# A change to a kernel

A Trainium2 kernel in raw Bass for eight cores. Each change is traced through the code before it is run; then its result is given, and at the end why.

## The inputs

From the reference program:

~~~python
D_MODEL = 1024
BATCH = 1
SEQ = 1024
DEPTH = 1
GRID_W = 64
CTX_LEN = 256
N_MLA_HEADS = 8
MLA_Q_RANK = 256
MLA_KV_RANK = 128
MLA_NOPE_DIM = 64
MLA_ROPE_DIM = 32
MLA_QK_DIM = MLA_NOPE_DIM + MLA_ROPE_DIM
MLA_V_DIM = 64
N_GLA_HEADS = 4
GLA_DK = 64
GLA_DV = 128
GLA_GATE_RANK = 16
GLA_GATE_NORM = 16.0
GLA_CHUNK = 64
D_FF = 2816
MACARON_WEIGHT = 0.5
Q_BLOCK = 128
ROPE_BASE = 10000.0
EPS = 1e-6
N_MOD = 9
D_MLA_OUT = N_MLA_HEADS * MLA_V_DIM
D_GLA_OUT = N_GLA_HEADS * GLA_DV
D_MIX = D_MLA_OUT + D_GLA_OUT
IN_SPLITS = (MLA_Q_RANK, MLA_KV_RANK + MLA_ROPE_DIM, N_GLA_HEADS * GLA_DK, N_GLA_HEADS * GLA_DK,
             D_GLA_OUT, D_GLA_OUT, 2 * GLA_GATE_RANK)
D_IN = 256 + 160 + 256 + 256 + 512 + 512 + 32
kernel_name = "hybrid_mla_gla_macaron_dit_block"
_drawn_inputs = setup_inputs
def setup_inputs(seed: int = 0) -> dict:
    key = jax.random.key(seed)
    ks = jax.random.split(key, 24)
    f32 = jnp.float32
    nrm = lambda k, shape, s: jax.random.normal(k, shape, f32) * s
    L, D = DEPTH, D_MODEL
    return {
        "x": nrm(ks[0], (BATCH, SEQ, D), 1.0),
        "c": nrm(ks[1], (BATCH, D), 1.0),
        "ctx": nrm(ks[2], (BATCH, CTX_LEN, D), 1.0),
        "c_ctx": nrm(ks[3], (D,), 1.0),
        "w_ada": nrm(ks[4], (L, D, N_MOD * D), 0.5 * D ** -0.5),
        "b_ada": nrm(ks[5], (L, N_MOD * D), 0.02),
        "norm_pre": 1.0 + nrm(ks[6], (L, 3, D), 0.05),
        "norm_post": 1.0 + nrm(ks[7], (L, 3, D), 0.05),
        "ffn1_w_in": nrm(ks[8], (L, D, 2 * D_FF), D ** -0.5),
        "ffn1_w_out": nrm(ks[9], (L, D_FF, D), D_FF ** -0.5),
        "ffn2_w_in": nrm(ks[10], (L, D, 2 * D_FF), D ** -0.5),
        "ffn2_w_out": nrm(ks[11], (L, D_FF, D), D_FF ** -0.5),
        "w_in": nrm(ks[12], (L, D, D_IN), D ** -0.5),
        "mla_q_norm": 1.0 + nrm(ks[13], (L, MLA_Q_RANK), 0.05),
        "mla_w_qb": nrm(ks[14], (L, MLA_Q_RANK, N_MLA_HEADS * MLA_QK_DIM), MLA_Q_RANK ** -0.5),
        "mla_kv_norm": 1.0 + nrm(ks[15], (L, MLA_KV_RANK), 0.05),
        "mla_w_kvb": nrm(ks[16], (L, MLA_KV_RANK, N_MLA_HEADS * (MLA_NOPE_DIM + MLA_V_DIM)), MLA_KV_RANK ** -0.5),
        "gla_w_a_fwd": nrm(ks[17], (L, GLA_GATE_RANK, N_GLA_HEADS * GLA_DK), GLA_GATE_RANK ** -0.5),
        "gla_b_a_fwd": nrm(ks[18], (L, N_GLA_HEADS * GLA_DK), 0.1),
        "gla_w_a_bwd": nrm(ks[19], (L, GLA_GATE_RANK, N_GLA_HEADS * GLA_DK), GLA_GATE_RANK ** -0.5),
        "gla_b_a_bwd": nrm(ks[20], (L, N_GLA_HEADS * GLA_DK), 0.1),
        "gla_norm": 1.0 + nrm(ks[21], (L, GLA_DV), 0.05),
        "w_out": nrm(ks[22], (L, D_MIX, D), D_MIX ** -0.5),
    }
def setup_inputs(seed=0):
    import zlib
    import numpy as np
    out = dict(_drawn_inputs(seed))
    spreads = {}
    factors = {'norm_post': 2.913,
     'mla_q_norm': 8.0,
     'mla_kv_norm': 8.0,
     'gla_b_a_fwd': 6.474,
     'gla_b_a_bwd': 6.363,
     'gla_norm': 20.797}
    for name, (base, spread) in spreads.items():
        noise = np.random.default_rng([zlib.crc32(name.encode()), seed]).standard_normal(out[name].shape)
        drawn = base * np.exp(spread * noise) if base else spread * noise
        out[name] = __import__('jax').numpy.asarray(drawn.astype(out[name].dtype))
    for name, factor in factors.items():
        out[name] = (out[name] * factor).astype(out[name].dtype)
    return out
~~~

## The kernel

This version passes the check below. Parts that the changes do not touch are left out, as marked.

~~~python
from contextlib import ExitStack
import numpy as np
import concourse.bass as bass
from concourse import mybir
CORES = 8
P = 128
D = 1024
DK = D // P
LAT = 1024
CTX = 256
TOK = LAT + CTX
FF = 2816
FJ = FF // P
HEADS, NOPE, ROPE, VD = 8, 64, 32, 64
QK = NOPE + ROPE
QRANK, KVRANK = 256, 128
GH, GDK, GDV, GRANK = 4, 64, 128, 16
GATES = GH * GDK
# ... lines 19 to 21 left out
BANK = 512
# ... lines 23 to 31 left out
CHUNKS = [(0, 512, 0), (512, 512, 0), (1024, 256, 1)]
# ... lines 33 to 36 left out
def split3(pe, acc, w, x, start, stop):
    pe.matmul(acc, w[0], x[0], start=start, stop=False)
    pe.matmul(acc, w[0], x[1], start=False, stop=False)
    return pe.matmul(acc, w[1], x[0], start=False, stop=stop)
def flat(ap):
    return ap.rearrange("p a b -> p (a b)")
def build(nc, x_t, cond, cond_cols, w_shift, w_ada, b_ada, pre, post, f1_in, f1_out, f2_in, f2_out, w_ks, w_tm, w_ow,
          rope_wa, consts_d, mask_d, gnorm_d, w_qb, w_kvb, w_out, out):
    with ExitStack() as ctx:
        def sem(name):
            return ctx.enter_context(nc.semaphore(name))
# ... lines 48 to 50 left out
        def put(name, shape, dt, at=None):
            size = int(np.prod(shape[1:])) * (1 if dt == U8 else 4)
            at = plan["at"] if at is None else at
            t = nc.alloc_sbuf_tensor_at(name, list(shape), dt, offset=at)
            plan["at"] = at + -(-size // 32) * 32
            assert plan["at"] <= end, (name, plan["at"] - end)
            return t
        bank = ctx.enter_context(nc.psum_tensor("bank", [P, 8, BANK], F32))
        ones = put("ones", [P, P], F32)
# ... lines 60 to 75 left out
        def kb(n):
            return arena + n * 1024
# ... lines 78 to 113 left out
        a_hi = [put(f"a_hi{c}", [P, DK, w], F32R, at=kb((40, 72, 104)[c])) for c, (_, w, _) in enumerate(CHUNKS)]
        a_lo = [put(f"a_lo{c}", [P, DK, w], F32R, at=kb((56, 88, 112)[c])) for c, (_, w, _) in enumerate(CHUNKS)]
# ... lines 116 to 118 left out
        UW = BANK + CTX
# ... lines 120 to 130 left out
        own = put("own", [P, D], F32, at=kb(4))
# ... lines 132 to 145 left out
        tm_raw = put("tm_raw", [P, DK, 3 * GATES], F32, at=kb(120))
        tm_lo = put("tm_lo", [P, DK, 3 * GATES], F32R, at=kb(120))
        assert plan["at"] == kb(144)
        ks_hi = put("ks_hi", [P, DK, 2 * P], F32R, at=kb(172))
# ... lines 150 to 159 stand in the diff
        kv_ring = put("kv_ring", [P, 4, 3 * GATES], F32, at=kb(177))
        zo = put("zo", [P, 4, P], F32, at=kb(153))
        cum = put("cum", [P, 4, P], F32)
# ... lines 163 to 321 left out
            dve.wait_ge(gains_done, 1)
        class Norms:
            def __init__(self, n, room, steps, post_s, pre_s):
# ... lines 325 to 345 stand in the diff
            kind, c = q.steps[n]
            if kind == "post":
# ... lines 348 to 359 stand in the diff
            link(act, "act", act.activation(r, bank[:, norm_bank(q, n), 0:w], ACT.Ln, bias=eps[:, :], scale=1.0 / D))
            act.activation(r, r, ACT.Exp, scale=-0.5).then_inc(q.rooted, 1)
        def norm_high(act, q, c, k):
            _, w, which = CHUNKS[c]
            if k == 0:
                act.wait_ge(gains_done, q.pre_s + 2)
            act.wait_ge(q.scaled, q.steps.index(("pre", c)) * DK + k + 1)
            act.activation(a_hi[c][:, k], q.room.tmp[:, k % 2, 0:w], ACT.Identity,
                           bias=mods[:, 3 * q.pre_s, k, which:which + 1]).then_inc(q.hi, 1)
        def norm_scale(dve, q, n, k):
            kind, c = q.steps[n]
            _, w, which = CHUNKS[c]
            if k == 0:
                dve.wait_ge(q.rooted, n + 1)
# ... lines 374 to 395 left out
        n2 = Norms("n2", room1, [(kind, c) for c in (0, 2, 1) for kind in ("post", "pre")], 0, 1)
        NCH, N2_STEPS = len(CHUNKS), len(n2.steps)
        H = FJ
# ... lines 399 to 410 left out
        s_comb, s_hi_s, s_lo_s, p_mm, p1_s, u_s, silu_s, uo_s, uh_s, ul_s = (
            sem(n) for n in ("s_comb", "s_hi", "s_lo", "p_mm", "p1", "u_add", "silu", "u_done", "u_high", "u_low"))
        u_out = [sem(f"u_out{i}") for i in range(5)]
        def adds_before(n):
            return NU * (n - 1)
# ... lines 416 to 425 left out
        def x_load(sp, q):
# ... lines 427 to 429 left out
            t0 = 0 if q == 0 else BANK
# ... lines 431 to 436 left out
        def n1_split(q, k):
            if q == 1:
                return bc_hi[:, k], bc_lo[:, k]
            hi, lo = (((b_hi[0], b_lo[0]), (b_hi[1], b_lo[1])) if q == 0 else
# ... lines 441 to 459 left out
        def n1_rooted(act, q):
            act.wait_ge(n1_stat, DK * (q + 1))
            r = n1_rstd(q)
            link(act, "act", act.activation(r, n1_bank(q), ACT.Ln, bias=eps[:, :], scale=1.0 / D))
            act.activation(r, r, ACT.Exp, scale=-0.5).then_inc(n1_root, 1)
# ... lines 465 to 474 left out
        def n1_low(dve, q, k):
            dve.wait_ge(b_hi_s, DK * q + k + 1)
            c = int(q == 1)
            hi, lo = n1_split(q, k)
# ... lines 479 to 509 left out
        def w1_load(sp, n):
            pair, half = divmod(n, 2)
            if n == 1:
                sp.wait_ge(n1_stat, DK * 3)
            if n >= 2:
                sp.wait_ge(s_lo_s, entry(n - 1, 0))
            for i in range(2):
                sp.dma_start(w1_raw[:, n % 2, i], f1_in[2 * (2 * pair + i) + half]).then_inc(w1_in[n % 2], 16)
# ... lines 518 to 533 left out
        def s_high(act, n, e):
            g = entry(n, e)
            if n == 0 or S_AT[e] is None:
                act.wait_ge(w1_in[n % 2], 32 * (n // 2 + 1))
            else:
                act.wait_ge(s_comb, 4 * (n - 1) + S_AT[e] + 1)
            if g >= RING:
                entry_read(act, g - RING)
            act.activation(s_hi[g % RING][:, :, :], s_source(n, e), ACT.Copy).then_inc(s_hi_s, 1)
        def s_low(dve, n, e):
            g = entry(n, e)
            dve.wait_ge(s_hi_s, g + 1)
            dve.tensor_tensor(s_lo[g % RING][:, :, :], s_source(n, e), s_hi[g % RING][:, :, :].bitcast(F32), ALU.subtract)\
                .then_inc(s_lo_s, 1)
# ... lines 548 to 561 left out
        def product(pe, n, i):
# ... lines 563 to 573 left out
            hi, lo = s_of(n, i)
# ... lines 575 to 577 left out
        def context_product(pe, n, tile):
# ... lines 579 to 588 left out
            for k in range(DK):
                hi, lo = s_of(n, (((0, 1), (7, 6)) if n else ((0, 1), (2, 3)))[tile][k // 4])
# ... lines 591 to 636 left out
        def first_scalar(act):
# ... lines 638 to 675 left out
            for n in range(1, H):
# ... lines 677 to 679 left out
                if n > 1:
                    s_high(act, n, 3)
# ... lines 682 to 694 stand in the diff
                    s_high(act, n + 1, 0)
                    s_high(act, n + 1, 1)
# ... lines 697 to 700 left out
                if n + 1 < H:
                    s_high(act, n + 1, 2)
                if value:
                    silu(n, 2, 6)
                    silu(n, 3, 7)
# ... lines 706 to 713 stand in the diff
                dve.tensor_tensor(out, a, bank[:, b], ALU.add).then_inc(u_s, 1)
            def place(n, b, own):
                if n % 2:
                    return own[:, :]
                rows_out(dve, b, n // 2)
                return v_block(b)
            def times(n, b, own, adds):
                if n % 2 == 0:
                    return
                dve.wait_ge(u_s, adds_before(n) + adds)
                dve.wait_ge(silu_s, 5 if n == 1 else 5 * (n // 2) + b + 1)
                dve.tensor_tensor(v_block(b), v_block(b), own[:, :], ALU.mult).then_inc(uo_s, 1)
# ... lines 726 to 780 left out
            for n in range(1, H):
                value = n % 2 == 0
                def unit(i):
                    if (n, i) in UNIT_AT:
                        ada_unit(dve, UNIT_AT[n, i])
# ... lines 786 to 830 stand in the diff
                def unit_load(i):
                    if (n, i) in UNIT_AT and UNIT_AT[n, i] + 1 < len(UNITS):
                        ada_load(sp, UNIT_AT[n, i] + 1)
                if not gate:
                    u_store(sp, n - 1, 3)
                unit_load(0)
# ... lines 837 to 844 stand in the diff
                if n == H - 1:
                    for s in range(4):
# ... lines 847 to 860 left out
        Y_A = [(0, mh, j) for mh in range(2) for j in range(FJ)]
# ... lines 862 to 864 left out
        U_LOADS = 2 * len(Y_STEPS) // 4
# ... lines 866 to 884 left out
        def u_load(sp, s):
# ... lines 886 to 899 left out
            t0, w = (0, UW) if c == 0 else (UW, BANK)
            for dst, src in ((u_hi, u_h), (u_lo, u_l)):
                sp.dma_start(dst[s % 4][:, 0:w].bitcast(F32), src[j, :, t0:t0 + w]).then_inc(u_in[s % 4], 16)
        def y_high(act, s):
            act.wait_ge(w2_in[s % 4], 16 * (W2_BEFORE + s // 4 + 1))
            if s >= 4:
                y_read(act, s - 4)
            elif s == 0:
                act.wait_ge(s_lo_s, entry(H, 0))
            act.activation(w2_hi[:, s % 4], w2_raw[:, s % 4], ACT.Copy).then_inc(y_w_hi, 1)
        def y_low(dve, s):
            dve.wait_ge(y_w_hi, s + 1)
            if s < 4:
                entry_read(dve, entry(H - 1, 3 + s // 2))
            dve.tensor_tensor(w2_lo[:, s % 4], w2_raw[:, s % 4], w2_hi[:, s % 4].bitcast(F32), ALU.subtract)\
                .then_inc(y_w_lo, 1)
        def y_product(pe, s):
# ... lines 917 to 927 stand in the diff
                    if j == 0:
                        claim(pe, ("y", c, m))
                    last = split3(pe, bank[:, y_bank(c, m), 0:x.stop - x.start],
                                  (w2_hi[:, s % 4, i * P:(i + 1) * P], w2_lo[:, s % 4, i * P:(i + 1) * P]),
                                  (u_hi[s % 4][:, x], u_lo[s % 4][:, x]), j == 0, j == FJ - 1)
                    if j == FJ - 1:
                        last.then_inc(b_full(("y", c, m)), 1)
            if j < FJ - 1:
                last.then_inc(y_mm, 1)
# ... lines 937 to 939 left out
        def many(kind, *n):
            return [(kind, i) for i in n]
        def mixed():
            after = {s: [] for s in range(len(Y_STEPS))}
            def at(s, *items):
                after[s].extend(items)
            B = len(Y_A)
            at(8, ("ksl", 0), ("x", 0))
            at(12, ("x", 2))
            at(21, *(("ev", (c, m)) for m in range(4) for c in (0, 2)))
            at(43, *(("ev", (c, m)) for m in range(4, DK) for c in (0, 2)))
            at(B + 2, ("x", 1))
# ... lines 952 to 971 stand in the diff
            for s in range(len(Y_STEPS)):
                if s + 2 < len(Y_STEPS):
# ... lines 974 to 993 stand in the diff
        RAW, OW_SLOTS = 4, 4
        MIX = mixed()
# ... lines 996 to 1012 left out
        turns, had = {}, [0] * 8
        def turn(name, b):
            turns[name] = b, had[b]
            had[b] += 1
        six = 0
        for kind, i in MIX + STEPS:
            if kind == "y":
                _, mh, j = Y_STEPS[i]
                if j == 0:
                    for m in range(4 * mh, 4 * mh + 4):
                        for c, _ in y_chunks(i):
                            turn((kind, c, m), y_bank(c, m))
# ... lines 1025 to 1033 stand in the diff
            elif kind == "lv":
                turn(("lv", i, 0), 4)
                turn(("lv", i, 1), 5)
# ... lines 1037 to 1043 left out
        for kind, i in STEPS:
# ... lines 1045 to 1047 left out
        bank_full = [sem(f"bank_full{b}") for b in range(8)]
# ... lines 1049 to 1051 left out
        def claim(pe, name):
            b, n = turns[name]
            if n:
                pe.wait_ge(bank_free[b], n)
            return bank[:, b]
        def full(eng, name):
            b, n = turns[name]
            eng.wait_ge(bank_full[b], n + 1)
            return bank[:, b]
        def claim_norm(pe, n):
            pe.wait_ge(bank_free[6 + n], 2)
        def freed(eng, name):
            b, n = turns[name]
            eng.wait_ge(bank_free[b], n + 1)
        def b_full(name):
# ... lines 1067 to 1072 stand in the diff
                pe.wait_ge(wide_free[g], n)
            else:
                for b in range(3 * g, 3 * g + 3):
# ... lines 1076 to 1089 left out
        tm_in = [*((u_in[i], U_LOADS) for i in range(4)), (sem("tm_in4"), 0)]
        wq_in, wkv_in, mask_in, rope_in, gnorm_in = (sem(f"{n}_in") for n in ("wq", "wkv", "mask", "rope", "gnorm"))
        ow_hi_s, ks_lo_s, ow_lo_s, ow_mm, tm_hi_s, tm_lo_s, ga_out, own_ones, own_out, qa_scaled, gate_out = (
            sem(n) for n in ("ow_hi", "ks_lo_s", "ow_lo_s", "ow_mm", "tm_hi_s", "tm_lo_s", "ga_out", "own_ones", "own_out",
                             "qa_scaled", "gate_out"))
# ... lines 1095 to 1109 left out
        KS_LOADS, LOADS = 4, 20
# ... lines 1111 to 1119 left out
        def stat(name, n=0, width=1):
# ... lines 1121 to 1152 left out
        def raw_load(sp, l):
            if l == 0:
                sp.wait_ge(p_mm, steps_before(H))
# ... lines 1156 to 1166 stand in the diff
                t0, w, _ = CHUNKS[c]
                sp.dma_start(xin[c][:, :, :], x_t[:, :, t0:t0 + w]).then_inc(x_again[c][0], 16)
            for kind, i in MIX:
# ... lines 1170 to 1173 left out
                    xin_load(i)
                if kind == "ksl":
                    for l in range(KS_LOADS):
# ... lines 1177 to 1187 stand in the diff
                sp.wait_ge(tm_hi_s, k - TM_IN + 1)
                tm_load(k)
            full(sp, ("side", 1))
# ... lines 1191 to 1226 left out
        def second_tensor(pe):
            def h(i):
                acc = claim(pe, ("h", i))
                pe.wait_ge(n2.rooted, 2)
# ... lines 1231 to 1249 stand in the diff
                pe.wait_ge(ow_lo_s, r + 1)
                last = split3(pe, acc, (a_hi[0][:, k, 0:P], a_lo[0][:, k, 0:P]),
                              split_of(KS_LOADS + r)[0:2], k == 0, k == DK - 1)
                last.then_inc(ow_mm if k < DK - 1 else b_full(name), 1)
            def gT(_):
# ... lines 1255 to 1258 left out
                last.then_inc(b_full(("gT", 0)), 1)
            def kT(_):
# ... lines 1261 to 1265 left out
            def zo_(_):
# ... lines 1267 to 1344 left out
            def kvs(c):
                t0, w, _ = CHUNKS[c]
# ... lines 1347 to 1413 left out
            def row(i):
                pe.wait_ge(gains_done, 4)
                col = (gain_post[:, 1], gain_pre[:, 2], mods[:, 6], gain_post[:, 2])[i]
                for half in range(2):
# ... lines 1418 to 1421 left out
                    last.then_inc(b_full(("row", i, half)), 1)
# ... lines 1423 to 1426 left out
            def mT(_):
                acc = flat(wide_claim(pe, ("mT", 0)))
                for name in (("pv", HEADS - 1), ("pv", HEADS - 2), ("o", 0)):
                    freed(pe, name)
# ... lines 1431 to 1438 stand in the diff
                do.get(kind, skip)(i)
            assert wide % 2 == 0
            pe.wait_ge(wide_free[0], wide // 2)
# ... lines 1442 to 1497 left out
        def second_scalar(act):
            def copy(dst, src):
                return act.activation(dst, src, ACT.Copy)
            def root(name, width):
# ... lines 1502 to 1507 left out
            def h(i):
                if i == 0:
                    act.wait_ge(n2.scaled, 2 * DK)
                    full(act, ("h", 1))
                src = full(act, ("h", i))
# ... lines 1513 to 1524 stand in the diff
                act.wait_ge(own_out, 1)
                link(act, "act", act.activation(src[:, 0:QRANK], src[:, 0:QRANK], ACT.Square, accum_out=stat("qa")))
                root("qa", QRANK).then_inc(b_free(("oa", 0)), 1)
            def og(_):
                src = full(act, ("og", 0))
                act.activation(gg, src, ACT.Silu).then_inc(b_free(("og", 0)), 1)
                act.preload_act_table_set(EXP_LN)
            def ts(k):
                if k == 0:
                    act.wait_ge(n2.scaled, N2_STEPS * DK)
                    full(act, ("og", 0))
                landed, loads = tm_in[k % TM_IN]
                act.wait_ge(landed, 16 * (loads + k // TM_IN + 1))
                copy(tm_hi[:, k], tm_raw[:, k]).then_inc(tm_hi_s, 1)
            def gT(_):
                src = full(act, ("gT", 0))
                copy(flat(gq[:, :, :]), src[:, 0:2 * P]).then_inc(b_free(("gT", 0)), 1)
            def kT(_):
                src = full(act, ("kT", 0))
                copy(flat(gk[:, :, :]), src[:, 0:2 * P]).then_inc(b_free(("kT", 0)), 1)
            def zo_(_):
# ... lines 1546 to 1571 left out
            def E(t):
# ... lines 1573 to 1575 left out
                act.activation(decayed[:, t % 2], src, ACT.Exp, scale=1 / GATE_NORM).then_inc(b_free(("E", t)), 1)
            def T(_):
                src = full(act, ("T", 0))
                act.activation(stat("decay", 0, GH)[0:GDK], src[0:GDK, 0:GH], ACT.Exp, scale=1 / GATE_NORM)\
                    .then_inc(b_free(("T", 0)), 1)
            def kvs(c):
# ... lines 1582 to 1589 stand in the diff
                link(act, "act", act.activation(r, src[:, 0:w], ACT.Ln, bias=eps[:, :], scale=1.0 / KVRANK))
                act.activation(r, r, ACT.Exp, scale=-0.5).then_inc(b_free(("kvs", c)), 1)
            def wq(_):
                act.wait_ge(wq_in, 16)
                full(act, ("gk", 7))
                copy(wq_hi[:, :, :], wq_raw[:, :, :]).then_inc(wq_hi_s, 1)
            def wkv(_):
# ... lines 1597 to 1600 left out
                copy(wkv_hi[:, :], wkv_raw[:, :]).then_inc(wkv_hi_s, 1)
            def qT(_):
                freed(act, ("qT", 0))
                copy(qn_hi[:, :, :], qn[:, :, :]).then_inc(qn_hi_s, 1)
# ... lines 1605 to 1667 left out
            def g1_high(g, halves=HALVES):
# ... lines 1669 to 1676 left out
                for x in halves:
                    copy(g1_hi[g % 2][:, x], g1_raw[g % G_SLOTS][:, x]).then_inc(g1_hi_s, 1)
            def skip(_):
                pass
            do = {"gT": gT, "kT": kT, "zo": zo_, "tm": tm,
                  "ld": ld, "g1": lambda i: g1_high(0, HALVES[i:i + 1]), "qd": qd, "z": z, "E": E, "T": T, "kvs": kvs, "wq": wq, "wkv": wkv, "qT": qT, "kvn": kvn,
                  "q": q, "rot": rot, "V": V, "K": K, "exp": exp, "t": t_, "o": o, "row": row, "mT": mT, "wo": wo}
            def own_high(r):
                hi, _, src = split_of(KS_LOADS + r)
                act.wait_ge(raw_in[(KS_LOADS + r) % RAW], 16 * ((KS_LOADS + r) // RAW + 1))
                if r >= OW_SLOTS:
                    own_read(act, r - OW_SLOTS)
                copy(hi, src).then_inc(ow_hi_s, 1)
            def scaled_(x):
                n, k = x
                kind, c = n2.steps[n]
# ... lines 1693 to 1699 stand in the diff
                mix_do.get(kind, skip)(i)
            for kind, i in STEPS:
                do.get(kind, skip)(i)
            for k in range(4, DK):
                wo(k)
            def g2_high(g):
# ... lines 1706 to 1710 left out
                copy(g2_hi[:, g % 2], g2_raw[g % G_SLOTS][:, :, :]).then_inc(g2_hi_s, 1)
# ... lines 1712 to 1747 left out
            act.activation(sq_junk[:, :], y, ACT.Square, accum_out=stat("y2")).then_inc(own_sq, 1)
            act.wait_ge(own_sq, 2)
            root("y2", D).then_inc(own_root, 1)
        def minus_on(dve):
            def minus(dst, src, hi):
                return dve.tensor_tensor(dst, src, hi.bitcast(F32), ALU.subtract)
            def own_low(r):
                hi, lo, src = split_of(KS_LOADS + r)
                dve.wait_ge(ow_hi_s, r + 1)
                minus(lo, src, hi).then_inc(ow_lo_s, 1)
            return minus, own_low
# ... lines 1759 to 1765 stand in the diff
                if c == 2:
                    dve.tensor_copy(dst, src[r, 0:w]).then_inc(b_free(("side", c)), 1)
# ... lines 1768 to 1771 left out
                dve.tensor_tensor(dst, dst, src[r, 0:w], ALU.add).then_inc(b_free(("side", c)), 1)
            def oa(_):
                freed(dve, ("oa", 0))
                dve.tensor_scalar(q_a, q_a, stat("qa"), None, ALU.mult).then_inc(qa_scaled, 1)
            def ts(k):
                dve.wait_ge(tm_hi_s, k + 1)
                minus(tm_lo[:, k], tm_raw[:, k], tm_hi[:, k]).then_inc(tm_lo_s, 1)
            def zo_(_):
# ... lines 1780 to 1962 left out
                dve.scalar_tensor_tensor(out=mix[:, x], in0=src[:, VD:2 * VD], scalar=stat("sum", h), in1=mix[:, x],
                                         op0=ALU.mult, op1=ALU.add).then_inc(b_free(("pv", h)), 1)
# ... lines 1965 to 1978 left out
            def evacuate(x):
                c, m = x
                src = full(dve, ("y", c, m))
                dve.tensor_copy(res[c][:, m], src[:, 0:CHUNKS[c][1]]).then_inc(b_free(("y", c, m)), 1)
            def scaled_(x):
                n, k = x
                if n2.steps[n][0] == "post":
# ... lines 1986 to 1988 left out
                    if k == DK - 1:
                        norm_add(dve, n2, n, k)
                else:
                    if k >= 2:
# ... lines 1993 to 2000 stand in the diff
            for kind, i in MIX:
                mix_do.get(kind, skip)(i)
# ... lines 2003 to 2054 left out
            dve.scalar_tensor_tensor(out=h_tok[:, :], in0=tmp[:, :], scalar=stat("y2"), in1=h_tok[:, :], op0=ALU.mult,
                                     op1=ALU.add).then_inc(own_sum, 1)
        def second_pool(pool):
            pool.wait_ge(p_mm, steps_before(H))
            for l in range(KS_LOADS):
                hi, lo, src = split_of(l)
# ... lines 2061 to 2067 stand in the diff
            pool.memset(keep[:, :], 1.0).then_inc(filled, 1)
            pool.wait_ge(filled, CONST_FILLS + 1)
            for b in range(3):
                last = pool.memset(keep[:, b * P:b * P + 1], 0.0)
            last.then_inc(filled, 1)
            pool.wait_ge(n2.scaled, N2_STEPS * DK)
# ... lines 2074 to 2122 left out
        def _(act):
# ... lines 2124 to 2136 left out
                n1_square(act, 1, k)
            for k in range(DK):
                n1_high(act, 0, k)
# ... lines 2140 to 2149 stand in the diff
        def _(pe):
            pe.wait_ge(filled, CONST_FILLS)
            for k in range(DK):
# ... lines 2153 to 2159 left out
        def _(dve):
# ... lines 2161 to 2173 left out
            minus, own_low = minus_on(dve)
# ... lines 2175 to 2181 left out
def lay_out(x, c, ctx, c_ctx, w_ada, b_ada, norm_pre, norm_post, ffn1_w_in, ffn1_w_out, ffn2_w_in, ffn2_w_out, w_in,
# ... lines 2183 to 2195 left out
    at = np.cumsum([0, QRANK, KVRANK, ROPE, GATES, GATES, GH * GDV, GH * GDV, 2 * GRANK])
# ... lines 2197 to 2210 left out
    kv = mla_w_kvb[0].reshape(P, HEADS, 2, NOPE)
# ... lines 2212 to 2218 left out
    for core in range(CORES):
        order = (np.arange(LAT) + core * P) % LAT
        own = {"x_t": np.concatenate([x[0][order], ctx[0]]).T.reshape(DK, P, TOK).transpose(1, 0, 2)}
# ... lines 2222 to 2253 left out
~~~

## The check

Each version is built for the chip and then run in the instruction-level simulator with its race detector on. The run must end, and the outputs must be finite and agree with the reference within bounds. A version can fail by a data race, a semaphore race, a deadlock, NaN or inf, wrong values, a read of memory that it has not written, or a refusal by the build. The simulator fills memory that was never written with NaN and refuses most reads of bytes that still belong to an earlier tile.

## Change 1, to the kernel above

~~~diff
--- before.py
+++ after.py
@@ -150,10 +150,10 @@
         ks_lo = put("ks_lo", [P, DK, 2 * P], F32R)
         RAW, OW_SLOTS = 4, 4
         ks_raw = put("ks_raw", [P, 4, BANK], F32, at=kb(189))
-        OW_AT = (138, 32, 36, 132)
-        ow_hi = [put(f"ow_hi{i}", [P, BANK], F32R, at=kb(OW_AT[i])) for i in range(OW_SLOTS)]
-        ow_lo = [put(f"ow_lo{i}", [P, BANK], F32R, at=kb(OW_AT[i] + 2)) for i in range(OW_SLOTS)]
-        raw = [put(f"raw{i}", [P, BANK], F32, at=kb(OW_AT[i] + 2)) for i in range(OW_SLOTS)]
+        OW_AT = ((138, 140), (32, 34), (36, 38), (191, 196))
+        ow_hi = [put(f"ow_hi{i}", [P, BANK], F32R, at=kb(OW_AT[i][0])) for i in range(OW_SLOTS)]
+        ow_lo = [put(f"ow_lo{i}", [P, BANK], F32R, at=kb(OW_AT[i][1])) for i in range(OW_SLOTS)]
+        raw = [put(f"raw{i}", [P, BANK], F32, at=kb(OW_AT[i][1])) for i in range(OW_SLOTS)]
         kvx = put("kvx", [P, TOK], F32, at=kb(189))
         side = put("side", [P, TOK], F32)
         assert plan["at"] == kb(199)
@@ -325,21 +325,42 @@
                 self.room, self.steps, self.post_s, self.pre_s = room, steps, post_s, pre_s
                 if self.posts():
                     self.added = sem(f"{n}_added")
-                self.hi, self.lo, self.squared, self.stat, self.rooted, self.scaled = (
-                    sem(f"{n}_{x}") for x in ("hi", "lo", "squared", "stat", "rooted", "scaled"))
+                self.hi, self.lo, self.squared, self.summed, self.stat, self.rooted, self.scaled = (
+                    sem(f"{n}_{x}") for x in ("hi", "lo", "squared", "summed", "stat", "rooted", "scaled"))
             def posts(self):
                 return [c for kind, c in self.steps if kind == "post"]
         def norm_bank(q, n):
             return 6 + n % 2
+        SUMMED = 4
         def norm_sq(q, n, k):
+            if n < SUMMED and k == 0:
+                return q.room.rstd[:, n % 2]
             return sq_first[:, k] if n == 0 else q.room.sq[:, k % 2]
+        def norm_stats(n):
+            return n if n < SUMMED else SUMMED + (n - SUMMED) * DK
+        def norm_accumulate(dve, q, n, k):
+            w = CHUNKS[q.steps[n][1]][1]
+            dve.wait_ge(q.squared, n * DK + k + 1)
+            if k >= 2:
+                dve.wait_ge(q.summed, n * (DK - 1) + k - 1)
+            acc = norm_sq(q, n, 0)[:, 0:w]
+            dve.tensor_tensor(acc, acc, norm_sq(q, n, k)[:, 0:w], ALU.add).then_inc(q.summed, 1)
+        def norm_bank_claim(pe, q, n):
+            if n >= 2:
+                pe.wait_ge(q.rooted, n - 1)
+            else:
+                claim_norm(pe, n)
+        def norm_total(pe, q, n):
+            w = CHUNKS[q.steps[n][1]][1]
+            norm_bank_claim(pe, q, n)
+            pe.wait_ge(q.summed, (n + 1) * (DK - 1))
+            pe.matmul(bank[:, norm_bank(q, n), 0:w], ones[:, :], norm_sq(q, n, 0)[:, 0:w], start=True,
+                      stop=True).then_inc(q.stat, 1)
         def norm_sum(pe, q, n, k):
             w = CHUNKS[q.steps[n][1]][1]
             pe.wait_ge(q.squared, n * DK + k + 1)
-            if n >= 2 and k == 0:
-                pe.wait_ge(q.rooted, n - 1)
-            if n < 2 and k == 0:
-                claim_norm(pe, n)
+            if k == 0:
+                norm_bank_claim(pe, q, n)
             pe.matmul(bank[:, norm_bank(q, n), 0:w], ones[:, :], norm_sq(q, n, k)[:, 0:w], start=(k == 0),
                       stop=(k == DK - 1)).then_inc(q.stat, 1)
         def norm_square(act, q, n, k):
@@ -348,12 +369,19 @@
                 freed(act, ("y", c, k))
             else:
                 act.wait_ge(q.added, q.posts().index(c) * DK + k + 1)
-            if n * DK + k >= 2 and n:
-                act.wait_ge(q.stat, n * DK + k - 1)
+            if n < SUMMED:
+                if k == 0 and n >= 2:
+                    act.wait_ge(q.scaled, (n - 1) * DK)
+                if k and n:
+                    act.wait_ge(q.summed, n * (DK - 1) + max(k - 2, 0))
+            elif n == SUMMED and k < 2:
+                act.wait_ge(q.summed, n * (DK - 1))
+            else:
+                act.wait_ge(q.stat, norm_stats(n) + k - 1)
             act.activation(norm_sq(q, n, k)[:, 0:CHUNKS[c][1]], res[c][:, k], ACT.Square).then_inc(q.squared, 1)
         def norm_root(act, q, n):
             w = CHUNKS[q.steps[n][1]][1]
-            act.wait_ge(q.stat, (n + 1) * DK)
+            act.wait_ge(q.stat, norm_stats(n + 1))
             if n >= 2:
                 act.wait_ge(q.scaled, (n - 1) * DK)
             r = q.room.rstd[:, n % 2, 0:w]
@@ -682,13 +710,20 @@
                     s_high(act, n, 4)
                 if value:
                     u_high(act, n - 1, 4)
+                if n == 1:
+                    for e in (5, 6, 7):
+                        s_high(act, n, e)
                 p1(n)
                 if value:
                     silu(n, 0, 1)
                 else:
                     u_high(act, n, 0)
-                for e in (5, 6, 7):
-                    s_high(act, n, e)
+                if n > 1:
+                    for e in (5, 6, 7):
+                        s_high(act, n, e)
+                if n == H - 1:
+                    for s in range(2):
+                        y_high(act, s)
                 if n == 7:
                     cond_latent_again(act)
                 if n + 1 < H:
@@ -706,8 +741,6 @@
                 else:
                     u_high(act, n, 2)
                     u_high(act, n, 3)
-            for s in range(2):
-                y_high(act, s)
             u_high(act, H - 1, 4)
         def first_vector(dve):
             def plus(out, a, b):
@@ -786,45 +819,52 @@
                 if value:
                     times_ctx(n - 1)
                     u_low(dve, n - 1, 3)
-                unit(0)
                 if n > 1:
                     s_low(dve, n, 3)
                     s_low(dve, n, 4)
+                unit(0)
                 if value:
                     u_low(dve, n - 1, 4)
+                if n == 1:
+                    for e in (5, 6, 7):
+                        s_low(dve, n, e)
                 c11(n)
+                if n > 1:
+                    s_low(dve, n, 5)
+                    s_low(dve, n, 6)
                 unit(1)
-                for e in (5, 6, 7):
-                    s_low(dve, n, e)
+                if n > 1:
+                    s_low(dve, n, 7)
                 if not value:
                     u_low(dve, n, 0)
                 if n + 1 < H:
                     for i in range(4):
                         s_sum(dve, n + 1, i)
+                    s_low(dve, n + 1, 0)
                 unit(2)
-                if n + 1 < H:
-                    s_low(dve, n + 1, 0)
                 u2(n)
                 u4(n)
                 c12(n)
                 if n + 1 < H:
                     s_low(dve, n + 1, 1)
+                else:
+                    for s in range(2):
+                        y_low(dve, s)
                 if not value:
                     u_low(dve, n, 1)
-                unit(3)
                 u3(n)
                 c22(n)
+                unit(3)
                 if n + 1 < H:
                     s_low(dve, n + 1, 2)
                 if not value:
                     u_low(dve, n, 2)
                 c21(n)
-            for s in range(2):
-                y_low(dve, s)
             times_ctx(H - 1)
             u_low(dve, H - 1, 3)
             u_low(dve, H - 1, 4)
         def first_sync(sp):
+            w1_load(sp, 2)
             ada_load(sp, 0)
             for n in range(1, H):
                 gate = n % 2 == 1
@@ -837,8 +877,8 @@
                 if not gate:
                     u_store(sp, n - 1, 4)
                 unit_load(1)
-                if n + 1 < H:
-                    w1_load(sp, n + 1)
+                if n + 2 < H:
+                    w1_load(sp, n + 2)
                 if gate:
                     u_store(sp, n, 0)
                 unit_load(2)
@@ -917,11 +957,12 @@
             c_, mh, j = Y_STEPS[s]
             if s == 0:
                 pe.wait_ge(p1_s, H - 1)
-                pe.wait_ge(u_s, adds_before(H))
             pe.wait_ge(y_w_lo, s + 1)
             pe.wait_ge(u_in[s % 4], 32 * (s // 4 + 1))
             for i in range(4):
                 m = 4 * mh + i
+                if s == 0:
+                    pe.wait_ge(u_s, adds_before(H - 1) + (1, 6, 6, 7)[i])
                 if s == 0 and i == 3:
                     pe.wait_ge(uo_s, 5 * (H // 2))
                 for c, x in y_chunks(s):
@@ -952,20 +993,22 @@
             at(B + 21, *(("ev", (1, m)) for m in range(4)))
             for k in range(DK):
                 at(B + k // 4, ("sq", (0, k)))
-                at(B + 5 + k, ("sq", (1, k)))
-                at(B + 14 + k // 2, ("sq", (2, k)))
-                at(B + 26 + k // 2, ("sq", (3, k)))
-                at(B + 3 + k, ("sc", (0, k)))
-                at(B + 24 + k // 2, ("sc", (2, k)))
-            at(B + 2, ("root", 0))
-            at(B + 13, ("root", 1), *many("h", 0, 1))
-            at(B + 18, ("root", 2))
+                at(B + 4 + k, ("sc", (0, k)))
+                at(B + 6 + k, ("sq", (1, k)))
+                at(B + 16 + k // 2, ("sq", (2, k)))
+                at(B + 28 + k // 2, ("sq", (3, k)))
             for k in range(DK + 2):
-                at(B + 14 + k, ("sc", (1, k)))
-                at(B + 32 + k // 2, ("sc", (3, k)))
+                at(B + 16 + k, ("sc", (1, k)))
+            for k in range(DK):
+                at(B + 26 + k // 2, ("sc", (2, k)))
+            for k in range(DK + 2):
+                at(B + 34 + k // 2, ("sc", (3, k)))
+            for n, x in enumerate((2, 14, 20, 32)):
+                at(B + x, ("acc", n))
+                at(B + x + 1, ("sum", n), ("root", n))
+            at(B + 17, *many("h", 0, 1))
             at(B + 24, *many("hc", 0, 1))
-            at(B + 30, ("root", 3))
-            at(B + 38, *many("owl", *range(OW_SLOTS - 1)))
+            at(B + 38, *many("owl", *range(OW_SLOTS)))
             for k in range(4):
                 at(B + 40 + k, ("sq", (4, k)))
             order = []
@@ -974,20 +1017,44 @@
                     order.append(("w", s + 2))
                 order.append(("y", s))
                 order += after[s]
-            own = [x for r in range(2 * DK) for x in [("ow", r), ("own", r), ("owl", r + OW_SLOTS)]
-                   if x[0] != "owl" or x[1] < 2 * DK]
-            order += [("kv", 0), *(("ev", (1, m)) for m in range(4, DK)), ("owl", OW_SLOTS - 1),
-                      *(("sq", (4, k)) for k in range(4, DK)), ("root", 4), ("side", 0), ("kvc", 0), ("kv", 2),
-                      ("side", 2)]
+            order += many("ow", 0, 1, 2, 3)
+            order += [("ev", (1, m)) for m in range(4, DK)]
+            for k in range(4):
+                order += [("sq", (4, 4 + k)), ("own", k)]
+            order += [("root", 4), *many("owl", *range(4, 8)), *many("tml", *range(4))]
+            parts = [("kq", (c, m, k)) for c in (0, 2) for m in range(2) for k in range(DK)]
+            def some(n):
+                nonlocal order, parts
+                order, parts = order + parts[:n], parts[n:]
+            some(2)
             for k in range(DK):
-                order += [("sc", (4, k))] + ([("sq", (5, k - 2))] if k >= 2 else [])
-            order += [("sq", (5, DK - 2)), ("sq", (5, DK - 1)), ("sidec", 0), ("kvc", 2), *own[0:3 * 4], ("root", 5),
-                      ("sidec", 2), *own[3 * 4:3 * 8]]
-            rest = own[3 * 8:]
-            for k in range(DK + 2):
-                order += [("sc", (5, k))] + ([x for x in rest if x[0] in ("ow", "own") and x[1] == DK + k]) + (
-                    [x for x in rest if x[0] == "owl" and x[1] - OW_SLOTS == DK + k])
-            order += [("oac", 0), ("kv", 1), ("side", 1), ("ogc", 0), *many("ts", *range(TM_IN)), ("kvc", 1),
+                order.append(("sc", (4, k)))
+                if k == DK - 1:
+                    order += many("ow", 4, 5)
+                if k:
+                    order.append(("sq", (5, k - 1)))
+                some(1)
+            order += [("ow", 6), ("sq", (5, DK - 1)), ("root", 5), ("ow", 7), ("kvc", 0)]
+            for r in range(4, 8):
+                order += [("own", r), ("owl", r + 4)]
+            for k in range(DK + 4):
+                if 2 <= k < DK + 2:
+                    order.append(("owh", 6 + k))
+                if k < DK + 2:
+                    order.append(("sc", (5, k)))
+                if 3 <= k < DK + 3:
+                    order.append(("owd", 5 + k))
+                if 2 <= k < DK + 2:
+                    order += [("kq", (1, m, k - 2)) for m in range(2)]
+                if k >= 4:
+                    order.append(("own", 4 + k))
+                    if 8 + k < 2 * DK:
+                        order.append(("owl", 8 + k))
+                some(3 if k < 2 else 2)
+                if k == 6:
+                    order.append(("sidec", 0))
+            assert not parts
+            order += [("kvc", 2), ("sidec", 2), ("oac", 0), ("ogc", 0), *many("ts", *range(TM_IN)), ("kvc", 1),
                       ("sidec", 1), *many("ts", *range(TM_IN, DK))]
             return order
         TM_IN = 5
@@ -1025,9 +1092,12 @@
             elif kind == "own":
                 if i % DK == 0:
                     turn(("oa" if i < DK else "og", 0), 5 if i < DK else 4)
-            elif kind in ("h", "kv", "side", "gT", "zo", "kT"):
-                turn((kind, i), {"h": 4 + i, "kv": (4, 0, 5)[i], "side": (1, 2, 3)[i], "gT": 4, "zo": 5,
-                                 "kT": 4}[kind])
+            elif kind == "kq":
+                c, m, k = i
+                if k == 0:
+                    turn((("kv", "side")[m], c), ((4, 0, 3), (1, 2, 3))[m][c])
+            elif kind in ("h", "gT", "zo", "kT"):
+                turn((kind, i), {"h": 4 + i, "gT": 4, "zo": 5, "kT": 4}[kind])
             elif kind == "tm":
                 turn(("gv", i), 2 * (i % 2))
                 turn(("gk", i), 2 * (i % 2) + 1)
@@ -1067,6 +1137,9 @@
             return bank_full[turns[name][0]]
         def b_free(name):
             return bank_free[turns[name][0]]
+        def kq_bank(name, c):
+            t0 = CTX if name == "side" and c == 2 else 0
+            return bank[:, turns[name, c][0], t0:t0 + CHUNKS[c][1]]
         def wide_claim(pe, name):
             g, n = wide_turns[name]
             if n:
@@ -1156,11 +1229,13 @@
             if l == KS_LOADS:
                 sp.wait_ge(n2.scaled, 4 * DK)
             if l == KS_LOADS + 3:
-                full(sp, ("y", 1, DK - 1))
+                sp.wait_ge(ks_lo_s, KS_LOADS)
             if l >= KS_LOADS + RAW:
                 own_read(sp, l - KS_LOADS - RAW)
             sp.dma_start(split_of(l)[2], w_ks[l] if l < KS_LOADS else w_ow[l - KS_LOADS]).then_inc(raw_in[l % RAW], 16)
         def second_sync(sp):
+            def tm_load(k):
+                sp.dma_start(tm_raw[:, k], w_tm[k]).then_inc(tm_in[k % TM_IN][0], 16)
             def xin_load(c):
                 if c == 0:
                     sp.wait_ge(p_mm, steps_before(H))
@@ -1177,11 +1252,10 @@
                         raw_load(sp, l)
                 if kind == "owl":
                     raw_load(sp, KS_LOADS + i)
-            def tm_load(k):
-                sp.dma_start(tm_raw[:, k], w_tm[k]).then_inc(tm_in[k % TM_IN][0], 16)
-            full(sp, ("y", 1, DK - 1))
-            for k in range(4):
-                tm_load(k)
+                if kind == "tml":
+                    if i == 0:
+                        full(sp, ("y", 1, DK - 1))
+                    tm_load(i)
             full(sp, ("og", 0))
             tm_load(4)
             for k in range(TM_IN, DK):
@@ -1231,19 +1305,22 @@
                 for k in range(4):
                     last = pe.transpose(acc[:, k * P:(k + 1) * P], res[0][:, 4 * i + k, 0:P], ident)
                 last.then_inc(b_full(("h", i)), 1)
-            def kv_or_side(name, c, m):
-                w = CHUNKS[c][1]
-                acc = claim(pe, (name, c))[:, 0:w]
-                pe.wait_ge(ks_lo_s, KS_LOADS)
-                if c != 1:
+            def kq(c, m, k):
+                name, w = ("kv", "side")[m], CHUNKS[c][1]
+                if k == 0 and not (m and c == 2):
+                    claim(pe, (name, c))
+                acc = kq_bank(name, c)
+                if c == 0 and m == 0 and k == 0:
+                    pe.wait_ge(ks_lo_s, KS_LOADS)
+                if c == 1:
+                    pe.wait_ge(n2.lo, 2 * DK + k + 1)
+                elif k == 0:
                     pe.wait_ge(n2.lo, DK * (c // 2 + 1))
                 x = slice(m * P, (m + 1) * P)
-                for k in range(DK):
-                    if c == 1:
-                        pe.wait_ge(n2.lo, 2 * DK + k + 1)
-                    last = split3(pe, acc, (ks_hi[:, k, x], ks_lo[:, k, x]), (a_hi[c][:, k], a_lo[c][:, k]), k == 0,
-                                  k == DK - 1)
-                last.then_inc(b_full((name, c)), 1)
+                last = split3(pe, acc, (ks_hi[:, k, x], ks_lo[:, k, x]), (a_hi[c][:, k], a_lo[c][:, k]), k == 0,
+                              k == DK - 1)
+                if k == DK - 1:
+                    last.then_inc(b_full((name, c)), 1)
             def own_col(r):
                 name, k = ("oa" if r < DK else "og", 0), r % DK
                 acc = claim(pe, name) if k == 0 else bank[:, turns[name][0]]
@@ -1431,8 +1508,11 @@
                 turned(acc, mix).then_inc(w_full(("mT", 0)), 1)
             def skip(_):
                 pass
-            do = {"h": h, "kv": lambda c: kv_or_side("kv", c, 0), "side": lambda c: kv_or_side("side", c, 1),
-                  "own": own_col, "y": lambda s: y_product(pe, s), "sq": lambda x: norm_sum(pe, n2, *x), "gT": gT, "kT": kT, "zo": zo_,
+            def sq_(x):
+                if x[0] >= SUMMED:
+                    norm_sum(pe, n2, *x)
+            do = {"h": h, "kq": lambda x: kq(*x), "own": own_col, "y": lambda s: y_product(pe, s), "sq": sq_,
+                  "sum": lambda n: norm_total(pe, n2, n), "gT": gT, "kT": kT, "zo": zo_,
                   "tm": tm, "lv": lv, "z": z, "E": E, "T": T, "S": S, "o": o, "kvs": kvs, "qT": qT, "q": q, "V": V,
                   "K": K, "s": s, "t": t_, "pv": pv, "row": row, "mT": mT}
             for kind, i in MIX + STEPS:
@@ -1513,12 +1593,12 @@
                 copy(h_tok[:, i * BANK:(i + 1) * BANK], src).then_inc(b_free(("h", i)), 1)
             def kv(c):
                 t0, w, _ = CHUNKS[c]
-                src = full(act, ("kv", c))
-                copy(kvx[:, t0:t0 + w], src[:, 0:w]).then_inc(b_free(("kv", c)), 1)
+                full(act, ("side" if c == 2 else "kv", c))
+                copy(kvx[:, t0:t0 + w], kq_bank("kv", c)).then_inc(b_free(("kv", c)), 1)
             def side_(c):
                 t0, w, _ = CHUNKS[c]
-                src = full(act, ("side", c))
-                copy(side[0:2 * GRANK, t0:t0 + w], src[0:2 * GRANK, 0:w]).then_inc(ga_out, 1)
+                full(act, ("side", c))
+                copy(side[0:2 * GRANK, t0:t0 + w], kq_bank("side", c)[0:2 * GRANK]).then_inc(ga_out, 1)
             def oa(_):
                 src = full(act, ("oa", 0))
                 copy(own[:, 0:BANK], src).then_inc(own_out, 1)
@@ -1582,8 +1662,8 @@
                 t0, w, _ = CHUNKS[c]
                 if c == 0:
                     full(act, ("gk", 7))
-                    for i in range(NCH):
-                        freed(act, ("kv", i))
+                    for x in (("kv", 0), ("kv", 1), ("side", 2)):
+                        freed(act, x)
                     act.activation(kv_sq[:, :], kvx[:, :], ACT.Square).then_inc(kv_squared, 1)
                 src = full(act, ("kvs", c))
                 r = kv_r[:, t0:t0 + w]
@@ -1693,7 +1773,7 @@
                 if kind == "pre" and k < DK:
                     norm_high(act, n2, c, k)
             mix_do = {"w": lambda s: y_high(act, s), "sq": lambda x: norm_square(act, n2, *x),
-                      "root": lambda n: norm_root(act, n2, n), "sc": scaled_, "hc": h, "ow": own_high, "kvc": kv,
+                      "root": lambda n: norm_root(act, n2, n), "sc": scaled_, "hc": h, "ow": own_high, "owh": own_high, "kvc": kv,
                       "sidec": side_, "oac": oa, "ogc": og, "ts": ts}
             act.preload_act_table_set(EXP_LN)
             for kind, i in MIX:
@@ -1759,7 +1839,8 @@
         def second_vector(dve, minus, own_low):
             def side_(c):
                 t0, w, _ = CHUNKS[c]
-                src = full(dve, ("side", c))
+                full(dve, ("side", c))
+                src = kq_bank("side", c)
                 dve.wait_ge(ga_out, SIDE_ORDER[c])
                 r, sine = slice(NOPE, QK), slice(QK, P)
                 dst = side[r, t0:t0 + w]
@@ -1993,8 +2074,12 @@
                         norm_low(dve, n2, n, k - 2)
                     if k < DK:
                         norm_scale(dve, n2, n, k)
-            mix_do = {"w": lambda s: y_low(dve, s), "ev": evacuate, "sc": scaled_,
-                      "ow": own_low, "sidec": side_, "oac": oa, "ts": ts}
+            def sq_(x):
+                n, k = x
+                if n < SUMMED and k >= 2:
+                    norm_accumulate(dve, n2, n, k - 1)
+            mix_do = {"w": lambda s: y_low(dve, s), "ev": evacuate, "sc": scaled_, "sq": sq_,
+                      "acc": lambda n: norm_accumulate(dve, n2, n, DK - 1), "ow": own_low, "owd": own_low, "sidec": side_, "oac": oa, "ts": ts}
             do = {"zo": zo_, "ld": ld, "g1": lambda i: g1_low(0, (i,)), "lv": lv, "G": G, "qd": qd, "z": z, "R": R,
                   "E": E, "S": S, "o": o, "kvn": kvn, "wq": wq, "wkv": wkv, "qT": qT, "q": q, "V": V, "K": K,
                   "max": maximum, "t": t_, "pv": pv, "mT": mT, "wo": wo}
@@ -2061,7 +2146,7 @@
                 pool.wait_ge(raw_in[l % RAW], 16 * (l // RAW + 1))
                 link(pool, "pool", pool.tensor_copy(hi, src))
                 pool.tensor_tensor(lo, src, hi.bitcast(F32), ALU.subtract).then_inc(ks_lo_s, 1)
-            pool.wait_ge(ow_lo_s, 2 * DK)
+            full(pool, ("og", 0))
             pool.memset(side[2 * GRANK:2 * GRANK + 1, :], 1.0).then_inc(own_ones, 1)
             pool.wait_ge(own_ones, 1)
             full(pool, ("side", 1))
@@ -2140,10 +2225,11 @@
                 n1_square(act, 2, k)
                 if k == 2:
                     n1_rooted(act, 1)
-            n1_rooted(act, 2)
             for q in (1, 2):
                 for k in range(DK):
                     n1_high(act, q, k)
+                    if q == 1 and k == 3:
+                        n1_rooted(act, 2)
             first_scalar(act)
             second_scalar(act)
         @block.tensor
~~~

### Trace

1. Inventory, in diff order.
- `OW_AT`: slot 3 moves to ow_hi3 at 191 KB, ow_lo3/raw3 at 196 KB.
- Norms: new semaphore `summed`; steps 0..3 add their squares on DVE in `rstd[n%2]`, then one matmul.
- `first_scalar`, `first_vector`: stage 1 entries 5..7 come earlier; `y_high`/`y_low` 0,1 move into n=H-1; units shift.
- `first_sync`: w1 loads run two stages ahead.
- `y_product`: waits on `u_s` per i.
- `mixed()`: new schedule; `kq`, `acc`, `sum`, `owh`, `owd`, `tml`.
- Turns: kv banks (4,0,3), side banks (1,2,3); kv 2 and side 2 share bank 3.
- `raw_load(7)` waits on `ks_lo_s`; tm loads 0..3 move into MIX.
- kvs waits, Pool wait on og, and `n1_rooted(2)` move.

2. Slot 3 bytes. ks_raw is 189..197 KB, kvx 189..194, side 194..199. ow_hi3 (191..193) covers kvx tokens 512..1023; raw3 (196..198) covers side tokens 512..1023. Both are chunk 1 only. Chunk 0 copies write 189..191 and 194..196; chunk 2 writes 193..194 and 198..199. `kvc 1` and `sidec 1` follow `ogc` on ACT, which waits for full og, so PE has finished own column 15. DVE's chunk 1 write waits on `ga_out`, which ACT raises after that.

3. Does ks_raw still need those bytes? `sp.wait_ge(ks_lo_s, KS_LOADS)` waits for all four Pool lows before DMA l=7. ACT writes ow_hi3 only after `raw_in[3]` reaches 32, so it inherits that order. Pool's memset of side row 32 spans 196..198 too; `full(pool, ("og", 0))` puts it after PE's last read of ow_lo3. Other tenants of 197..198 KB during the y phase are not printed.

4. Accumulation, step 0. ACT writes k=0 to rstd[0], k=1..7 to sq_first. DVE does k-1 at item (0,k) for k>=2, then `acc` does 7: seven increments. Add 1 waits for squared 2, add 2 for squared 3 and summed 1, add 7 for summed 6. The DVE's own read-after-write is therefore guarded, which matters because the Trainium skill's VectorE page says its drain is not a visibility fence. PE waits for summed 7.

5. Step 1. k=1 waits for summed 7, k=2 for 7, k=3 for 8, k=7 for 12. Buffer k-2 has been added exactly at 7+(k-2). Step 2, k=0 overwrites rstd[0]: scaled >= 8 covers DVE's step 0 reads. Step 3 needs 16. Step 4, k<2 waits for summed 28; k=2 waits for stat 4+1=5, its first matmul. Step 5, k=0 waits for 12-1=11, the matmul of k=6 in step 4. Roots wait for stat 1,2,3,4,12,20. All counts agree.

6. Can ACT and DVE block each other in step 1? `sq(1,k)` sits at B+6+k and `sc(0,k+1)` at B+5+k. With an add one column behind its scale, `added` k+1 is reached before ACT needs it. At B+28, sq(3,1) needs the second add of step 2, while sc(2,0..3) were issued by B+27. Last sq(3,7) at B+31 follows sc(2,7) at B+29. No cycle. The lag itself is in left-out lines, though the printed k==DK-1 tail suggests it.

7. Is rstd[0] free at B+0, earlier than the former root? The placement of room1 is not printed, and nothing printed shows a tenant there.

8. w1 loads. Load 2 is issued before the loop, loads 3..21 at n=1..19. Load n+2 waits for `entry(n+1,0)` lows, meaning all of stage n; slot parity matches. `unit_load(0)` and `unit_load(1)` precede that wait, so DVE's units before s_low(n,7) have data. ACT's w1_in waits for stage n precede those lows, so a later increment cannot meet them.

9. y_high in n=21 waits for all lows. DVE issues s_low(21,7) before u_low(21,0), and ACT has already issued s_high 7. The w2 loads follow u_store(21,0), fed by u_high(21,0), which ACT issues before y_high. No circle. y_low keeps its `entry_read`.

10. s_low(n+1,0) now precedes unit(2). At n=7 ACT runs `cond_latent_again` before s_high(8,0). Could that wait for unit(2) of n=7? Its body and UNIT_AT are left out; no printed line closes a cycle.

11. First y product: waits of 1, 6, 6, 7 adds. Adds run c11, u2, u4, c12, u3, c22, c21, seven in all, and i=3 also waits for uo_s 55. y_bank is left out; the counts fit banks {0,1}, {2,3,4,5}, {6,7}. The pattern is consistent, not proved.

12. Shared bank 3. kv 2 uses columns 0:256, side 2 uses 256:512. parts gives all kv 2 columns before side 2. The PSUM page of the Trainium skill says `first_mm` clears bits of the whole bank, not data; kv 2 is complete by then, so its sums stay. ACT waits for `full(("side",2))` before reading kv 2, so PE is not writing the bank. ACT's two copies precede DVE's read through `ga_out`. Frees are n+1 by ACT, n+2 by DVE; the next claim needs n+2.

13. parts: 2+8+3+3+2*8=32 by k=9, so `assert not parts` holds. kv 0 takes the first eight, before kvc 0. kq(1,m,k-2) waits for n2.lo 16+k-1, supplied by sc(5,k). m=0 and m=1 interleave in banks 0 and 2, separate zero regions.

14. Own ring. Highs: 0..3, 4..7, owh 8..15; lows owd 8..15; own 8..15 at k=4..11. owh 12 at k=6 needs own 8 at k=4, which needs owd 8 at k=3. Loads 8..11 follow own 4..7; loads 12..15 follow own 8..11 at k=4..7. No circle. own 8 claims bank 4 after kvc 0 freed it. oa in bank 5 follows h 1, copied at B+24.

15. tml: tm_raw 0..3 is 120..132 KB, below slot 0 at 138, above a_lo2, which ends at 120. It waits for full y(1,7). tm_load(4) at 132..135 still waits for og. tm_load(6), 138..141, comes later than og, so slot 0 is dead. It no longer follows the last own loads; a tenant of 120..132 beyond y is not printed.

16. `n1_rooted(2)` follows n1_high(1,3); all n1_high(0) precede it, so a reuse of rstd 0 is safe. DVE's scale of q=2 still waits for the root.

17. Weighing: every printed count balances. The riskiest new access is slot 3 over kvx and side, closed by the `ks_lo_s` wait and by full og. What remains is in unseen placements (room1, 197 KB, y_bank, cond_latent_again). The forecast is a pass.

Verdict before the run: it passes the check (chance of passing: 70 in 100).

### Result

The version passed the check. It also gave the right result on a Trainium2 chip.

## Why change 1 passed

A near version failed with a data race:

~~~text
PsumBankConflict: PSUM bank conflict (core 0): Activation READ(bank) and the earlier PE WRITE(bank) both use PSUM bank 3, partitions 0-31, and nothing orders them: the earlier instruction is PE instruction #4762 and engine Activation is only synchronized with PE instructions through #4726.
Prior Instruction I-8895 :  PE Matmult out=[dt.float32@bank_set+1792:[[4096, 128], [1, 256]]] in=[dt.float32r@a_hi2_123_set+1792:[[2048, 128], [1, 256]], dt.float32r@ks_lo_162_set+1920:[[2048, 128], [1, 128]]] start_tensor_calc=False stop_tensor_calc=True tile_size=(128, 128) tile_position=(0, 0)  update:S[bank_full3]++1
[cut]
~~~

From that version to this one:

~~~diff
--- before.py
+++ after.py
@@ -1594,5 +1594,5 @@
             def kv(c):
                 t0, w, _ = CHUNKS[c]
-                full(act, ("kv", c))
+                full(act, ("side" if c == 2 else "kv", c))
                 copy(kvx[:, t0:t0 + w], kq_bank("kv", c)).then_inc(b_free(("kv", c)), 1)
             def side_(c):
~~~

The tightest place is bank 3, which "kv" and "side" of chunk 2 now share. `kq_bank` puts kv 2 in columns 0 to 255 and side 2 in columns 256 to 511, and PE starts side 2 without a claim (`not (m and c == 2)`). Disjoint columns do not help: the Trainium skill's PSUM page says that two engines on one bank and quadrant collide whatever the address, and the message applies the same rule.

ACT's `kv(2)` is kept right by `full(act, ("side" if c == 2 else "kv", c))`. `parts` orders all eight kv 2 columns before the eight of side 2, so full side 2 means that PE has ended both groups.

The near version waited with `full(act, ("kv", c))`. That count is met when kv 2 ends, while side 2 is still to be written. Its message shows this: ACT reads bank 3, the earlier PE matmul reads `a_hi2` with `ks_lo` and ends a group (`stop_tensor_calc=True`, `update:S[bank_full3]++1`), and ACT is synchronized only through #4726, not #4762. The weight offset of 128 columns in `ks_lo` points to side 2, m = 1.

The first `start` of side 2 clears only written-bits of a group already complete, so kv 2's sums survive.

The trace in hindsight. The forecast was right. Step 12 decided it: "ACT waits for `full(("side",2))` before reading kv 2, so PE is not writing the bank" is exactly the line that the near version lacks. Step 17 ranked slot 3 over kvx and side as the riskiest access and did not name bank 3 there; steps 2 and 3 closed slot 3 against ks_raw, kvx and side. Steps 3, 6, 7, 10, 11 and 15 rested partly on left-out lines: the add's lag, room1's placement, `cond_latent_again`, `y_bank`, and tenants of 120 to 132 KB and of 197 to 198 KB; step 9 took the order of the w2 loads from unseen lines. The pass settles these doubts as to the check, and the chip run gave the right result.

To carry over. When two accumulation groups are put in disjoint columns of one PSUM bank and quadrant, and PE starts the second without a claim that waits for the first one's readers, check that each reader on another engine waits for the last matmul of both groups, not only for the group it reads.
